# A change to a kernel

A Trainium2 kernel in Tile. Each change is traced through the code before it is run; then its result is given, and at the end why.

## The inputs

From the reference program:

~~~python
D_MODEL = 1024
BATCH = 1
SEQ = 1024
DEPTH = 1
ATT_GROUPS = ((128, 1), (512, 4), (2048, 16))
ATT_HEADS_PER_GROUP = 8
ATT_HEAD_DIM = 64
N_ATT_HEADS = len(ATT_GROUPS) * ATT_HEADS_PER_GROUP
ATT_QKV = N_ATT_HEADS * ATT_HEAD_DIM
ATT_WIDTH = ATT_HEADS_PER_GROUP * ATT_HEAD_DIM
ALIBI_MAX_EXP = 8.0
NEG_INF = -1e30
HGRN_EXPAND = 128
HGRN_HEADS = D_MODEL // HGRN_EXPAND
HGRN_KEY = HGRN_EXPAND
HGRN_VAL = D_MODEL // HGRN_HEADS
HGRN_FDIM = HGRN_HEADS * HGRN_KEY
HGRN_WIDTH = HGRN_HEADS * HGRN_VAL
HGRN_CHUNK = 64
D_FF = ((8 * D_MODEL + 3 * 256 - 1) // (3 * 256)) * 256
DEEPNORM_ALPHA = (2.0 * DEPTH) ** 0.25
DEEPNORM_BETA = (8.0 * DEPTH) ** -0.25
LN_EPS = 1e-5
RMS_EPS = 1e-6
IN_SPLITS = (ATT_QKV, ATT_QKV, ATT_QKV,
             HGRN_FDIM, HGRN_FDIM, HGRN_FDIM,
             HGRN_WIDTH, HGRN_WIDTH,
             D_MODEL, D_MODEL)
IN_COL_SCALE = (1.0, 1.0, DEEPNORM_BETA, 1.0, 1.0, 1.0, DEEPNORM_BETA, 1.0, 1.0, 1.0)
def setup_inputs(seed: int = 0) -> dict:
    key = jax.random.key(seed)
    ks = jax.random.split(key, 20)
    f32 = jnp.float32
    def nrm(k, shape, scale):
        return jax.random.normal(k, shape, f32) * scale
    x = nrm(ks[0], (BATCH, SEQ, D_MODEL), 1.0)
    ln_in_g = 1.0 + nrm(ks[1], (D_MODEL,), 0.02)
    ln_in_b = nrm(ks[2], (D_MODEL,), 0.02)
    piece_keys = jax.random.split(ks[3], len(IN_SPLITS))
    w_in = jnp.concatenate(
        [nrm(pk, (DEPTH, D_MODEL, c), (D_MODEL ** -0.5) * sc)
         for pk, c, sc in zip(piece_keys, IN_SPLITS, IN_COL_SCALE)], axis=-1)
    hgrn_lb = nrm(ks[4], (2, DEPTH + 1, HGRN_FDIM), 0.1)
    hgrn_norm_g = 1.0 + nrm(ks[5], (DEPTH, HGRN_VAL), 0.02)
    w_att_up = nrm(ks[6], (DEPTH, ATT_WIDTH, D_MODEL), ATT_WIDTH ** -0.5)
    w_hgrn_up = nrm(ks[7], (DEPTH, HGRN_WIDTH, D_MODEL), HGRN_WIDTH ** -0.5)
    w_o = nrm(ks[8], (DEPTH, D_MODEL, D_MODEL), (D_MODEL ** -0.5) * DEEPNORM_BETA)
    ln1_g = 1.0 + nrm(ks[9], (DEPTH, D_MODEL), 0.02)
    ln1_b = nrm(ks[10], (DEPTH, D_MODEL), 0.02)
    w_ffn_in = nrm(ks[11], (DEPTH, D_MODEL, 2 * D_FF), (D_MODEL ** -0.5) * DEEPNORM_BETA)
    w_ffn_out = nrm(ks[12], (DEPTH, D_FF, D_MODEL), (D_FF ** -0.5) * DEEPNORM_BETA)
    ln2_g = 1.0 + nrm(ks[13], (DEPTH, D_MODEL), 0.02)
    ln2_b = nrm(ks[14], (DEPTH, D_MODEL), 0.02)
    return {"x": x, "ln_in_g": ln_in_g, "ln_in_b": ln_in_b, "w_in": w_in,
            "hgrn_lb": hgrn_lb, "hgrn_norm_g": hgrn_norm_g,
            "w_att_up": w_att_up, "w_hgrn_up": w_hgrn_up, "w_o": w_o,
            "ln1_g": ln1_g, "ln1_b": ln1_b, "w_ffn_in": w_ffn_in, "w_ffn_out": w_ffn_out,
            "ln2_g": ln2_g, "ln2_b": ln2_b}
def setup_inputs(seed=0):
    import zlib
    import numpy as np
    out = dict(_drawn_inputs(seed))
    spreads = {}
    factors = {'hgrn_lb': 8.0,
     'hgrn_norm_g': 23.431,
     'ln1_g': 7.75,
     'ln1_b': 7.914,
     'ln2_g': 20.715,
     'ln2_b': 21.707,
     'w_att_up': 4.952}
    for name, (base, spread) in spreads.items():
        noise = np.random.default_rng([zlib.crc32(name.encode()), seed]).standard_normal(out[name].shape)
        drawn = base * np.exp(spread * noise) if base else spread * noise
        out[name] = __import__('jax').numpy.asarray(drawn.astype(out[name].dtype))
    for name, factor in factors.items():
        out[name] = (out[name] * factor).astype(out[name].dtype)
    return out
~~~

## The kernel

This version passes the check below. Parts that the changes do not touch are left out, as marked.

~~~python
import math
from contextlib import ExitStack
import numpy as np
import concourse.bass as bass
import concourse.tile as tile
from concourse import mybir
from concourse._compat import with_exitstack
F32 = mybir.dt.float32
F32R = mybir.dt.float32r
I32 = mybir.dt.int32
AF = mybir.ActivationFunctionType
OP = mybir.AluOpType
# ... lines 13 to 15 left out
D = 1024
T = 1024
KT = D // 128
HALF = 512
# ... lines 20 to 32 left out
def make_tables():
# ... lines 34 to 36 left out
    for tau in range(4):
# ... lines 38 to 40 left out
        parts.append(t)
    i, u = p // 32, p % 32
    m = np.zeros((128, 8, 4, 2), np.float32)
    for tt in range(8):
        tok = (128 * tt - 64 + p) % T
        m[p, tt, tok % 4, tok // 512] = 1.0
    parts.append(m.reshape(128, 64))
    c = np.arange(256)
    rel = 64 + p[:, None] - c[None]
    parts.append(np.where(np.abs(rel) <= 64, -np.abs(rel), NEG).astype(np.float32))
    c = np.arange(192)
    for h in range(2):
        s = 128 * h + 4 * u + i
        rel = s[:, None] - (c[None] + 64 * h)
        parts.append(np.where(np.abs(rel) <= 64, -4 * np.abs(rel), NEG).astype(np.float32))
    c = np.arange(128)
    for h in range(2):
        e, il = i // 2, i % 2
        rel = 32 * h + u[:, None] - (c % 64)[None]
        same = il[:, None] == (c // 64)[None]
        parts.append(np.where(same, -16 * np.abs(rel), NEG).astype(np.float32))
    half = p // 64
    parts.append(((p[:, None] <= p[None]) | (half[:, None] > half[None])).astype(np.float32))
    parts.append(((p % 64)[:, None] >= np.arange(64)[None]).astype(np.float32))
# ... lines 65 to 68 left out
class Block:
    evac_ahead = 1000
    def __init__(self, ctx, tc, x, ln_in_g, ln_in_b, w_in, hgrn_lb, hgrn_norm_g, w_att_up, w_hgrn_up,
# ... lines 72 to 76 left out
        self.wa, self.wr, self.wo = w_att_up[0], w_hgrn_up[0], w_o[0]
# ... lines 78 to 82 left out
        self.psum = ctx.enter_context(tc.tile_pool(name="psum", bufs=1, space=PSUM))
        self.cst = ctx.enter_context(tc.tile_pool(name="cst", bufs=1))
        self.tiny = ctx.enter_context(tc.tile_pool(name="tiny", bufs=1))
# ... lines 86 to 88 left out
        dram = ctx.enter_context(tc.tile_pool(name="dram", bufs=1, space=DRAM))
# ... lines 90 to 97 left out
        self.ahs_d = scratch("ahs", 8)
# ... lines 99 to 115 left out
    def consts(self):
# ... lines 117 to 119 left out
        def rest():
            nc.scalar.dma_start(tb[:, 128:192], self.tabs[:, 640:704])
            nc.scalar.dma_start(tb[:, 192:384], self.tabs[:, 1600:TABW])
        self.rest = rest
# ... lines 124 to 136 left out
    def columns(self, pool):
# ... lines 138 to 141 left out
        for k, names in enumerate(((("in", 0), ("in", 1)), (("1", 0), ("1", 1), self.lbw, self.ng))):
            rows, r = pool.tile([64, 128], F32, name=f"vrows{k}"), 0
            for z in names:
                src, n = (self.ln[z[0]][z[1]], 8) if isinstance(z, tuple) else (z, 32 if z is self.lbw else 1)
                nc.scalar.dma_start(rows[r:r + n, :], bass.AP(tensor=src.tensor, offset=src.offset,
                                                              ap=[[128, n], [1, 128]]))
                r += n
            parts.append((rows, r))
            yield
        for k, (rows, r) in enumerate(parts):
            ps = self.ps_sd()
            nc.tensor.transpose(ps[:, :r], rows[:r, :], self.ident[:r, :r])
# ... lines 154 to 158 left out
            yield
    def vec_bcast(self, pool, src, name):
        t = pool.tile([128, D], F32, name=name)
        self.nc.scalar.dma_start(t, bass.AP(tensor=src.tensor, offset=src.offset, ap=[[0, 128], [1, D]]))
        return t
    def stats(self, pool, y, tag):
        nc = self.nc
        st = self.tiny.tile([128, 2, 6], F32, name=f"bn{tag}", tag="bnst", bufs=3)
        for j in range(2):
            nc.vector.bn_stats(st[:, j, :], y[:, HALF * j:HALF * (j + 1)])
        mv = self.tiny.tile([128, 4], F32, name=f"mv{tag}", tag="bnmv", bufs=3)
        self.rstd(mv, st)
        return mv
    def rstd(self, mv, st):
        nc = self.nc
        nc.vector.bn_aggr(mv[:, 0:2], st)
        nc.vector.tensor_scalar(mv[:, 2:3], mv[:, 1:2], LN_EPS, None, op0=OP.add)
        nc.gpsimd.tensor_tensor(mv[:, 2:3], mv[:, 2:3], self.mhalf[:, 0:1], OP.pow)
    def split(self, hi, lo, src, eng_hi="act", eng_lo="pool", key=None):
        nc = self.nc
        ins = nc.scalar.copy(hi, src) if eng_hi == "act" else nc.vector.tensor_copy(hi, src)
        if key == "x":
            self.ordered("xhi", ins)
        elif key == "w":
            last = self.gates.pop(0)
            if last:
                self.behind(ins, last)
            key = None
        self.cast = ins.ins.name
        e = nc.gpsimd if eng_lo == "pool" else nc.vector
        ins = e.tensor_sub(lo, src, hi.bitcast(F32))
        if key:
            self.ordered(key, ins)
        return ins
# ... lines 193 to 212 left out
    def weights(self, w, r0, nk, c0, pool=None, bufs=2):
        nc, wp = self.nc, pool or self.wp
        raw = self.wraw.tile([128, nk, 128], F32, name="w_raw", tag="wraw", bufs=bufs)
        nc.sync.dma_start(raw, w[r0:r0 + 128 * nk, c0:c0 + 128].rearrange("(k p) c -> p k c", p=128))
        out = []
        for k0 in range(0, nk, 4):
            hi, lo = self.granules(pool)
            self.split(hi, lo, raw[:, k0:k0 + 4, :])
            out += [(hi[:, k, :], lo[:, k, :]) for k in range(4)]
        return out
    def mm3(self, ps, whi, wlo, xhi, xlo, first, last, **kw):
# ... lines 224 to 226 left out
        self.product = nc.tensor.matmul(ps, wlo, xhi, start=False, stop=last, **kw).ins.name
    def project(self, w, nk, c0, xhi, xlo, evac):
        self.project_many([(w, nk, c0, evac, self.weights(w, 0, nk, c0))], xhi, xlo)
    def project_many(self, jobs, xhi, xlo):
        for h in range(2):
            s = slice(HALF * h, HALF * (h + 1))
            for _, nk, _, evac, ws in jobs:
                ps = self.ps_pj()
                for k, (hi, lo) in enumerate(ws):
                    self.mm3(ps, hi, lo, xhi[:, k, s], xlo[:, k, s], k == 0, k == nk - 1)
                with self.tc.high_priority(offset=self.evac_ahead):
                    evac(h, ps)
# ... lines 239 to 249 left out
        self.xb[n] = [self.xp.tile([128, 4, HALF], F32R, name=f"x{n}{z}", tag=f"x{n}{z}", bufs=1) for z in ("hi", "lo")]
    def phase0(self, pool, work):
# ... lines 252 to 256 left out
        w21 = [self.half("v21") for _ in range(4)]
# ... lines 258 to 263 left out
        def load(n=1):
            for _ in range(n):
                tt = len(xs)
                xs.append(pool.tile([128, D], F32, name="xt", tag="xt", bufs=7))
                for h in range(2 if tt == 0 else 1):
                    s = slice(HALF * h, HALF * (h + 1)) if tt == 0 else slice(0, D)
                    self.queued(xs[tt][:, s], self.x[128 * tt:128 * (tt + 1), s])
        def stats(tt):
            st = self.tiny.tile([128, 2, 6], F32, name="bn0", tag="bnst", bufs=3)
            for j in range(2):
                dve(nc.vector.bn_stats(st[:, j, :], xs[tt][:, HALF * j:HALF * (j + 1)]))
            mv = self.mv0[:, tt, :]
            dve(nc.vector.bn_aggr(mv[:, 0:2], st))
# ... lines 277 to 282 left out
        def turn(tt, q, ks=range(4)):
# ... lines 284 to 299 left out
        def hi(name, k, src, b=None):
            z = self.xb[name][0][:, k, :]
            return act(z, src[k], AF.Copy if b is None else AF.Identity, **({} if b is None else {"bias": b}))
        def lo(name, k, src, b=None):
# ... lines 304 to 307 left out
        def run(n=1):
            for _ in range(n):
                next(work)
        cols = self.columns(pool)
        load(4)
        next(cols)
        run()
        load(2)
        run()
        load()
        run()
        stats(0)
        next(cols)
        next(cols)
        for tt in range(4):
# ... lines 323 to 344 left out
        load()
        for tt in range(4):
# ... lines 347 to 352 left out
        self.rest()
        strict = False
        for tt in range(4, 8):
# ... lines 356 to 381 left out
        diff = self.tiny.tile([128, 4], F32, name="diff", tag="bnmv", bufs=3)
        nc.gpsimd.tensor_sub(diff, self.col["bin"][:, 4:8], self.col["bin"][:, 0:4])
        run(2)
        self.forms("t3")
        for k in range(4):
            hi("t3", k, w11, diff[:, k:k + 1])
            last = lo("t3", k, w11, diff[:, k:k + 1])
        run(2)
        self.forms("b22")
        for k in range(4):
            hi("b22", k, w22, bias[1][k])
            lo("b22", k, w22, bias[1][k])
        run()
        for k in range(4):
            self.behind(nc.gpsimd.tensor_sub(w21[k], w21[k], z2[k]), last.ins.name)
        self.forms("t4")
        for k in range(4):
            hi("t4", k, w21)
            lo("t4", k, w21)
        for _ in cols:
            pass
    def residual(self, pool, vecs):
# ... lines 404 to 418 stand in the diff
            return ps
        if g == 1 and kind != "q":
            return ps.rearrange("p (s r) -> p r s", r=4)
        return ps.rearrange("p (u i r) -> p r i u", i=4, r=4)
    @staticmethod
    def order_dst(t, g, kind):
        if g == 0:
            return t
        if g == 1 and kind != "q":
            return t.rearrange("p (r s) -> p r s", r=4)
        return t.rearrange("p (r i u) -> p r i u", r=4, i=4)
    def plain(self, dst, g=0, kind="v"):
        nc = self.nc
        def evac(l, ps, add):
            t = self.evh()
            o, s = self.order_dst(t, g, kind), self.order_src(ps, g, kind)
            if add is None:
                nc.scalar.copy(o, s)
            else:
                self.left(nc.vector.tensor_tensor(o, self.order_src(add, g, kind), s, OP.add))
            nc.sync.dma_start(dst[:, HALF * l:HALF * (l + 1)], t)
        return evac
    def tanhs(self, dst):
        nc = self.nc
        def evac(l, ps, add):
# ... lines 444 to 448 left out
        return evac
    def silu2(self, dst):
        nc = self.nc
        def evac(l, ps, add):
# ... lines 453 to 459 left out
        return evac
    def tiles(self):
        out, units = [], []
        for i in range(4):
            for h in (2 * i, 2 * i + 1):
                d = self.hg_d[h]
                for n, col, f in (("t0", HF, self.tanhs), ("t1", HB, self.tanhs), ("q", HQ, self.silu2),
                                  ("v", HI, self.plain), ("g", HG, self.silu2)):
                    out.append((col + 128 * h, f(d[n])))
                units.append((len(out), h, self.hgrn_pre, self.hgrn_side))
            for g in (1, 2, 0):
                for kind, off in (("q", AQ), ("k", AK), ("v", AV)):
                    out.append((off + 512 * g + 128 * i, self.plain(self.at_d[i][kind, g], g, kind)))
                if g == 2:
                    units.append((len(out), i, self.att_pre, self.att_far))
            units.append((len(out), i, self.near_pre, self.att_near))
        for i in range(16):
            out.append((GA + 128 * i, self.tanhs(self.tg_d[i])))
        return out, units
    ORDER = (1, 2, 6, 5, 7, 3, 4)
    def leave(self, pair, p, ps, s, keep, k1, k5):
        (_, f), (_, h) = pair
        with self.tc.high_priority(offset=self.evac_ahead):
            if p in (1, 6):
                s["u"] = keep(ps, k1)
            elif p == 5:
                s["m5"] = keep(ps, k5)
# ... lines 487 to 502 left out
    def stream(self, tiles, pool):
        nc, tc = self.nc, self.tc
        self.cols = [c for c, _ in tiles]
# ... lines 506 to 509 left out
        after = {6: "a11", 7: "a21", 3: "a12", 4: "a22"}
        A, first = [{}, {}], {}
        for g in range(2):
            A[g]["a11"] = self.block(0, g, "a11")
        yield
        for g in range(2):
            first[g, 1] = self.block(1, g, "a11", pool)
        for g in range(2):
            A[g]["a12"] = self.block(0, g, "a12")
        yield
        for b in ("a21", "a22"):
            for g in range(2):
                A[g][b] = self.block(0, g, b)
        yield
        state = [[{}, {}], [{}, {}]]
        ready = {}
        def early(n):
            return tc.high_priority(offset=self.evac_ahead if n > 1 else 0)
        def sums(i):
# ... lines 529 to 531 left out
            a = A[g]
            with early(n):
                if p == 6:
                    a["s1"] = self.blk.tile([128, 4, 128], F32, name="ws1", tag=f"s1{g}", bufs=1)
                    self.behind(nc.vector.tensor_add(a["s1"], a["a21"], a["a22"]))
                    nc.vector.tensor_sub(a["a11"], a["s1"], a["a11"])
                    nc.gpsimd.tensor_sub(a["a21"], a["a22"], a["a11"])
                    a["s3"], a["s2"] = a["a21"], a["a11"]
                elif p == 3:
                    self.behind(nc.vector.tensor_sub(a["a12"], a["a12"], a["s2"]))
                    a["s4"] = a["a12"]
        def prep(i):
# ... lines 544 to 546 left out
            if n == 1 and p == 2:
                first[g, 2] = self.block(1, g, "a12", pool)
            with early(n):
                ready[i] = self.granules()
                self.split(*ready[i], first[g, p] if n == 1 and p < 3 else A[g][self.PRODUCTS[p][0]],
                           key="w" if i < 4 else None)
            if p in after and 4 * n + 4 < len(tiles):
                A[g][after[p]] = self.block(n + 1, g, after[p])
# ... lines 555 to 558 left out
        def keep(ps, tag):
            t = self.ws.tile([128, HALF], F32, name="wkeep", tag=tag, bufs=1)
            nc.scalar.copy(t, ps)
            return t
        for i in range(3):
            prep(i)
        yield
        for i, (n, g, p) in enumerate(seq):
# ... lines 567 to 581 left out
            self.leave(tiles[4 * n + 2 * g:4 * n + 2 * g + 2], p, ps, s, keep,
                       f"k{5 if (n, p) == (1, 1) else 1}{g}", f"k5{g}")
            yield 4 * n + 2 * g + 2 if p == 4 else 0
    def slot(self, n, name, shape=(T,), dt=F32):
# ... lines 586 to 618 left out
    def att_bias(self, j, g):
        c0, c1 = ((0, 256), (256, 640), (640, 896))[g]
        n, two = c1 - c0, [self.half("bias") for _ in range(2 if g == 1 else 1)]
# ... lines 622 to 632 left out
    FAR = [(s, 128, s, 0) for s in (2, 3, 4, 5, 8)] + [(2, 640, 5, 640), (3, 640, 8, 640), (4, 640, 9, 0)]
# ... lines 634 to 636 left out
    def att_far(self, j, qk):
# ... lines 638 to 644 left out
        tiles = {n: self.slot(n, "pf") for n in (2, 3, 4, 5, 8)}
        tiles[9] = self.smt.tile([128, 256], F32, name="pf", tag="pf", bufs=1)
# ... lines 647 to 650 left out
        def P2(r, hd):
            s1, _, s, o = self.FAR[2 * r + hd]
# ... lines 653 to 655 left out
        yield 2
        for r in range(4):
            pss = [self.ps_sd() for _ in range(2)]
# ... lines 659 to 666 left out
            if r % 2:
                yield 2
        v1, v2 = self.fetch(0, "v1", d["v", 1], True), self.fetch(1, "v2", d["v", 2])
        k2 = k2.rearrange("p (h r i m) -> p r i h m", h=2, r=4, i=4)
        for b in range(2):
            pss = [self.ps_sd().rearrange("p (t c) -> p t c", t=4) for _ in range(2)]
# ... lines 673 to 686 left out
        for r in range(4):
            for hd in range(2):
                s1, _, s2, _ = self.FAR[2 * r + hd]
                for h in range(2):
                    c = 2 * r + h
                    if s1 == s2:
# ... lines 693 to 703 left out
        yield 2
        V1 = self.turned(v1.rearrange("p (k d) -> p k d", k=8), lambda kt: v1[:, 128 * kt:128 * kt + 128])
        self.turned(V2, lambda kt: V2[:, kt, :])
        yield 2
# ... lines 708 to 723 left out
        yield 1
        turn1(2)
        turn2(0)
        yield 1
# ... lines 728 to 731 left out
        yield 2
# ... lines 733 to 756 left out
        yield -1
    def to_rows0(self, perm, src):
# ... lines 759 to 765 left out
        for n, name in enumerate(("N12r", "L12r")):
# ... lines 767 to 770 left out
            out.append(self.att_small(name))
# ... lines 772 to 776 left out
    def att_near(self, j, pre):
# ... lines 778 to 782 left out
        yield 1
        P = []
        def rows(tt, hd):
# ... lines 786 to 789 left out
        for b in range(4):
            pss = [self.ps_sd().rearrange("p (t c) -> p t c", t=2) for _ in range(2)]
            P.append(self.slot((3, 4, 5, 8)[b], "p0", (2, 2, 256)))
# ... lines 793 to 815 left out
            for hd in range(2):
                for tt in (2 * b, 2 * b + 1):
                    for p, z in rows(tt, hd):
                        nc.scalar.activation(z, z, AF.Exp, bias=N0[p, hd, tt:tt + 1], scale=QSCALE,
                                             accum_out=L0[p, hd, tt:tt + 1])
            if b % 2:
                yield 2
# ... lines 823 to 836 left out
        yield 2
        kw = dict(skip_group_check=True)
        def tile(tt, hd):
            return P[tt // 2][:, hd, tt % 2, :]
        for b in range(4):
# ... lines 842 to 848 left out
            if b % 2:
                yield b
# ... lines 851 to 862 left out
        for kt in range(8):
            c = 128 * (kt % 4)
            todo.append((kt, O[kt // 4], c + (64 if kt == 0 else 0), c + 128, kt, 192 if kt == 0 else 128))
            t = kt + 1
            todo.append((kt, O[t % 8 // 4], 128 * (t % 4), 128 * (t % 4) + (64 if t == 8 else 128), t % 8, 0))
# ... lines 868 to 882 left out
        yield -1
# ... lines 884 to 914 left out
    def hgrn_dir(self, h, d, st):
        nc = self.nc
        ga, gb, gna = (z[:, d, h:h + 1] for z in (self.ga, self.gb, self.gna))
        t3 = st[f"t{d}"].rearrange("p (c i) -> p c i", i=128)
        q3 = st["q"].rearrange("p (c i) -> p c i", i=128)
        A = st["fa"][:, HALF * d:HALF * d + HALF].rearrange("p (c i) -> p c i", i=64)
        B = self.slot(7 + d, "fb", (8, 66))
        if d == 0:
            nc.gpsimd.memset(A[:, :, 0:1], 0.0)
            nc.gpsimd.memset(B[:, :, 65:66], 0.0)
            nc.scalar.activation(A[:, :, 1:64], t3[:, :, 65:128], AF.Identity, bias=gb, scale=ga)
            nc.scalar.activation(B[:, :, 0:65], t3[:, :, 0:65], AF.Identity, bias=gb, scale=ga)
        else:
            nc.gpsimd.memset(A[:, :, 63:64], 0.0)
            nc.gpsimd.memset(B[:, :, 0:1], 0.0)
            nc.scalar.activation(A[:, :, 0:63], t3[:, :, 0:63], AF.Identity, bias=gb, scale=ga)
# ... lines 931 to 936 left out
        scan(A, 64, d == 1)
# ... lines 938 to 943 left out
        yield
        for c in (slice(0, 4), slice(4, 8)):
            nc.vector.reciprocal(qd[:, c, far], A[:, c])
# ... lines 947 to 949 left out
        nc.vector.scalar_tensor_tensor(qd[:, :, far], q3[:, :, far], CQ, A, op0=OP.mult, op1=OP.mult)
        nc.vector.scalar_tensor_tensor(qd[:, :, near], q3[:, :, near], CQ, qd[:, :, near], op0=OP.mult, op1=OP.mult)
        st["qd", d], st["ki", d] = qd, t3
        dec = st["dec", d] = self.smt.tile([128, 3, 8], F32, name="dec", tag="dec", bufs=4)
        nc.gpsimd.tensor_copy(dec[:, 0, :], A[:, :, 63 if d == 0 else 0])
        nc.gpsimd.tensor_copy(dec[:, 1, :], B[:, :, 0 if d == 0 else 65])
        nc.gpsimd.tensor_mul(dec[:, 2, :], dec[:, 0, :], dec[:, 1, :])
    def hgrn_keys(self, st, d):
        nc, out = self.nc, []
        for b in (0, 1) if d == 0 else (1, 0):
            pt, kT = self.ps_sd(), self.half3("hkT")
            for k in range(4):
                nc.tensor.transpose(pt[:, 128 * k:128 * (k + 1)], st["ki", d][:, 4 * b + k, :], self.ident)
            nc.scalar.copy(kT, pt.rearrange("p (k c) -> p k c", k=4))
            out.append(kT)
        return out
    def hgrn_states(self, st, d, kT, vT):
        nc, dec = self.nc, st["dec", d]
# ... lines 968 to 970 left out
        for b in range(2):
            ps = self.ps_sd().rearrange("p (k c) -> p k c", k=4)
            part = [(jj, c, cs[4 * b + jj + 1]) for jj, c in enumerate(cs[4 * b:4 * b + 4]) if c != cs[-1]]
            for jj, c, _ in part:
# ... lines 975 to 989 left out
    def hgrn_scores(self, st, b):
        nc = self.nc
        px = self.ps_sd().rearrange("p (k c) -> p k c", k=4)
        py = self.ps_sd()[:, :256].rearrange("p (k c) -> p k c", k=4)
        N_, F_ = slice(0, 64), slice(64, 128)
        for jj in range(4):
            c = 4 * b + jj
            kf, qf, kb, qb = (st[n, d][:, c, :] for d in range(2) for n in ("ki", "qd"))
# ... lines 998 to 1010 left out
    def hgrn_out(self, st, b, am, vT, S):
        nc = self.nc
        po = self.ps_sd().rearrange("p (k c) -> p k c", k=4)
        for jj in range(4):
            c = 4 * b + jj
            terms = [(am[:, jj, :], vT[:, c, :])]
            if c > 0:
                terms.append((st["qd", 0][:, c, :], S[0][:, c, :]))
            if c < 7:
                terms.append((st["qd", 1][:, c, :], S[1][:, c, :]))
# ... lines 1021 to 1023 left out
        sq, on = self.half3("hsq"), self.half3("hon")
# ... lines 1025 to 1030 left out
    def hgrn_side(self, h, st):
        nc = self.nc
        v = self.fetch(5, "hv", self.hg_d[h]["v"])
        st["fa"] = self.slot(6, "fa")
        for d in range(2):
            for _ in self.hgrn_dir(h, d, st):
                yield 1
            if d == 0:
                yield 1
        sg = self.fetch(8, "hg", self.hg_d[h]["g"])
        yield 1
        vT = self.turned(v.rearrange("p (k d) -> p k d", k=8), lambda c: v[:, 128 * c:128 * c + 128])
        k0 = self.hgrn_keys(st, 0)
        yield 3
        S = {0: self.hgrn_states(st, 0, k0, vT)}
        k1 = self.hgrn_keys(st, 1)
        yield 3
        S[1] = self.hgrn_states(st, 1, k1, vT)
        yield 3
        am = [self.hgrn_scores(st, b) for b in range(2)]
        yield -2
        on = [self.hgrn_out(st, b, am[b], vT, S) for b in range(2)]
        yield 2
# ... lines 1054 to 1060 left out
    def pool(self, name, side="left"):
        return self.tc.tile_pool(name=name, bufs=1, side=side, reuse_waits="tile")
    def load_split(self, pool, src, hi, lo):
        raw = pool.tile([128, T], F32, name="st_raw", tag="st", bufs=4)
        self.nc.sync.dma_start(raw, src)
        self.split(hi, lo, raw)
    def phase1(self):
        tiles, units = self.tiles()
        blkpool, wspool, xpool = (self.pool(n, "right") for n in ("blk", "ws1", "xT"))
        self.blk, self.ws, self.xp = (z.__enter__() for z in (blkpool, wspool, xpool))
# ... lines 1071 to 1074 left out
        self.sm = self.evp = side.enter_context(self.pool("sm"))
        self.smt = side.enter_context(self.pool("smt"))
        self.pad(self.smt, SMT_PAD)
        self.cst1 = side.enter_context(self.pool("cst1"))
# ... lines 1079 to 1082 left out
        self.slp = side.enter_context(self.pool("slp"))
        there, wait, pre, now, late, free = 0, 0, None, None, -4, True
        for k in work:
            there = k or there
            if now:
                wait -= 1
                if wait <= 0:
                    w = next(now, None)
                    if w is None:
                        now = None
                    free = free or w is None or w < 0
                    wait = abs(w or 0)
            if units and there >= units[0][0]:
                n, i, fetch, rest = units[0]
                if free and pre is None:
                    pre = fetch(i)
                if now is None:
                    now, wait, free = rest(i, pre), 1, False
                    pre, units = None, units[1:]
            elif not units and not now:
                if late < 0:
                    pass
                elif late == 0:
                    side.close()
                    self.attp, self.stp, resp = (self.pool(z) for z in ("attp", "stp", "resp"))
                    ap, self.sp, self.evp = (z.__enter__() for z in (self.attp, self.stp, resp))
                    self.ap = ap
                    self.ah, self.al = (ap.tile([128, 4, T], F32R, name=f"att_{z}", tag=z, bufs=1) for z in ("hi", "lo"))
                elif late % 6 == 4 and late <= 22:
                    i = late // 6
                    self.load_split(self.sp, self.att_d[i], self.ah[:, i, :], self.al[:, i, :])
                late += 1
# ... lines 1115 to 1127 stand in the diff
            self.wrpool = self.pool("wr", "right")
            self.wraw = self.wrpool.__enter__()
            self.wspool = self.pool("ws", "right")
            self.ws = self.wspool.__enter__()
            self.rawpool = self.pool("rawp", "right")
            self.rawp = self.rawpool.__enter__()
            self.recp = self.pool("recp")
            rp = self.recp.__enter__()
            self.rh, self.rl = (rp.tile([128, KT, T], F32R, name=n) for n in ("rec_hi", "rec_lo"))
            mpool = self.pool("mp", "right")
            mp = mpool.__enter__()
            m0 = [self.rawp.tile([128, 2, HALF], F32, name=f"mT0{k}", tag="fraw", bufs=4) for k in range(4)]
            m1 = mp.tile([128, KT, HALF], F32, name="mT1")
            def mrow(k, h):
                return m1[:, k, :] if h else m0[k // 2][:, k % 2, :]
            sp = self.sp
            def tgate(i):
                t = sp.tile([128, T], F32, name="tg", tag="st", bufs=4)
                nc.sync.dma_start(t, self.tg_d[i])
                return t
            for d in range(8):
                t = tgate(d)
                def evac(h, ps, d=d, t=t):
                    s = slice(HALF * h, HALF * (h + 1))
                    nc.vector.scalar_tensor_tensor(mrow(d, h), t[:, s], 1.0, ps, op0=OP.add, op1=OP.mult)
                self.load_split(sp, self.rec_d[d], self.rh[:, d, :], self.rl[:, d, :])
                self.project(self.wa, 4, 128 * d, self.ah, self.al, evac)
# ... lines 1155 to 1179 stand in the diff
            raws = []
            def follow():
                mpool.__exit__(None, None, None)
                self.ffn_pools()
                self.again = {n: self.ffn_again(n) for n in ("b22", "t3")}
            def rest(t, y):
                with self.tc.high_priority(offset=2 * self.evac_ahead if t == 7 else 0):
                    mv = self.stats(yp, y, "1")
                    if t == 7:
                        nc.vector.tensor_scalar(y[:, 0:HALF], y[:, 0:HALF], mv[:, 0:1], mv[:, 2:3], op0=OP.subtract,
                                                op1=OP.mult)
                        self.normalise(yp, y[:, HALF:D], y[:, HALF:D], mv)
                    else:
                        self.normalise(yp, y, y, mv)
                    self.h1_blocks(yp, t, y, w11, last=t >= 3, then=follow if t == 7 else None)
                nc.scalar.dma_start(self.n1_d[t], y)
            for t in range(8):
                ms = []
                for k0 in (0, 4):
                    mh, ml = self.granules()
                    tk = slice(128 * (t % 4), 128 * (t % 4) + 128)
                    if t < 4:
                        for k in (0, 2):
                            self.split(mh[:, k:k + 2, :], ml[:, k:k + 2, :], m0[(k0 + k) // 2][:, :, tk],
                                       eng_lo="dve" if t == 0 and k0 else "pool")
                    else:
                        self.split(mh, ml, m1[:, k0:k0 + 4, tk])
                    ms += [(mh[:, k, :], ml[:, k, :]) for k in range(4)]
                y = yp.tile([128, D], F32, name="y1", tag="y1", bufs=2)
                nc.sync.dma_start(y, self.ahs_d[t])
                def half(hh, y=y, ms=ms, t=t):
                    ps = self.ps_pj()
                    for k, (mh, ml) in enumerate(ms):
                        whi, wlo = (z[:, k, :] for z in wo[hh])
                        self.mm3(ps, mh, ml, whi, wlo, k == 0, k == KT - 1)
# ... lines 1215 to 1221 left out
                if t == 1:
                    second[0](1)
                    rest(0, second[1])
                half(1)
                if t in (5, 6):
                    raws.append(self.ffn_raws(t - 5))
                if t == 6:
                    raws.append(self.ffn_raws(2, self.wraw, "wraw", 2))
                if t == 7:
                    self.first_groups = [self.wino_project(raws[f], lambda *a, f=f: self.first_evac[f](*a), 1 + f)
                                         for f in range(3)]
                    for g in self.first_groups:
                        next(g)
                rest(t, y)
    PRODUCTS = {5: ("s1", "t1"), 1: ("a11", "b11"), 2: ("a12", "b21"), 6: ("s2", "t2"), 3: ("s4", "b22"),
                7: ("s3", "t3"), 4: ("a22", "t4")}
    def h1_blocks(self, pool, t, y, w11, last=False, then=None):
# ... lines 1239 to 1241 left out
        def put(name, v):
            hi, lo = self.xb[name]
            self.split(hi[:, :, c], lo[:, :, c], v,
                       eng_lo="dve" if last else "pool")
# ... lines 1246 to 1269 left out
            nc.vector.scalar_tensor_tensor(t1[:, k, :], ps[k], gc[:, k:k + 1], w11[k][:, c], op0=OP.mult,
                                           op1=OP.subtract)
        b22 = scaled(1, self.transposed(y, 1), (0, 1, 2, 3) if t < 7 else (0, 2))
        put("t1", t1)
        nc.vector.tensor_sub(t2, b22, t1)
        put("t2", t2)
        later(0, "b22", b22)
        t3 = tmp()
        for k in range(4):
            nc.vector.scalar_tensor_tensor(t3[:, k, :], t2[:, k, :], bc[:, k:k + 1], w11[k][:, c], op0=OP.subtract,
                                           op1=OP.subtract)
        later(1, "t3", t3)
        if then:
            then()
        t4 = tmp()
        hi, lo = (z[:, :, c].bitcast(F32) for z in self.xb["b21"])
        nc.vector.tensor_sub(t4, hi, t2)
        nc.vector.tensor_add(t4, t4, lo)
        later(2, "t4", t4)
    def wino_a(self, A, name):
        nc = self.nc
        how = {"s1": ("a21", "a22", OP.add, nc.vector), "s2": ("s1", "a11", OP.subtract, nc.vector),
# ... lines 1292 to 1303 stand in the diff
        banks = {}
        def product(n, bank, first):
            a, b = self.PRODUCTS[n]
            hi, lo = self.granules()
            self.split(hi, lo, self.wino_a(A, a))
            xhi, xlo = self.xb[b]
            if first:
                banks[bank] = self.ps_pj() if ahead > 1 and bank != 2 or not ahead and bank == 2 else self.ps_sd()
            ps = banks[bank]
            for k in range(4):
                self.mm3(ps, hi[:, k, :], lo[:, k, :], xhi[:, k, :], xlo[:, k, :], first and k == 0, k == 3,
                         skip_group_check=True)
            return ps
        def keep(ps, pool=None, tag="wkeep", bufs=3):
            with self.tc.high_priority(offset=self.evac_ahead):
                t = (pool or self.ws).tile([128, D if pool else HALF], F32, name="wkeep", tag=tag, bufs=bufs)[:, :HALF]
                nc.scalar.copy(t, ps)
            return t
        def out(i, l, ps, add):
            with self.tc.high_priority(offset=self.evac_ahead):
                evac(i, l, ps, add)
        if not ahead:
            m5 = keep(product(5, 2, True))
            yield
        m1 = keep(product(1, 1, True))
        c11 = product(2, 3, True)
        if ahead:
            yield
# ... lines 1332 to 1338 stand in the diff
        out(0, 1, product(3, 2, False), u2)
        out(1, 1, product(7, 1, False), m5)
        yield
        out(1, 0, product(4, 1, False), None)
    def ffn_raws(self, f, pool=None, tag="fraw", bufs=4, after=None):
        out = []
        for c in (128 * f, D_FF + 128 * f):
            r = (pool or self.rawp).tile([128, KT, 128], F32, name="f_raw", tag=tag, bufs=bufs)
            ins = self.nc.sync.dma_start(r, self.wfi[:, c:c + 128].rearrange("(k p) c -> p k c", p=128))
            if after:
                self.behind(ins, after)
            out.append(r)
        return out
    def ffn_pools(self):
        self.abpool, self.fgpool = (self.pool(n, "right") for n in ("abp", "fg"))
        self.abp, self.fg = (z.__enter__() for z in (self.abpool, self.fgpool))
    def ffn_again(self, n):
        out = []
        for k in (0, 2):
            r = self.fg.tile([128, 2, HALF], F32, name="t_raw", tag="fgh" if k else "fgl", bufs=2)
            out.append((k, r, self.nc.sync.dma_start(r, self.td[("b22", "t3", "t4").index(n)][:, k:k + 2, :]).ins.name))
        return out
    def ffn_in(self):
        nc, fg = self.nc, self.fg
# ... lines 1363 to 1369 stand in the diff
            self.xb["t4"] = [hb.tile([128, 4, HALF], F32R, name=f"xt4{z}") for z in ("hi", "lo")]
            acts = [None] * NF
            def evac_of(f):
                c = acts[f] = fp.tile([128, T], F32, name="fc", tag="fc", bufs=4)
                th = fp.tile([128, T], F32, name="fth", tag="fth", bufs=2)
                def gate(s):
                    nc.scalar.activation(th[:, s], c[:, s], AF.Tanh, scale=0.5)
                    nc.vector.scalar_tensor_tensor(th[:, s], th[:, s], 1.0, c[:, s], op0=OP.add, op1=OP.mult)
                def evac(i, l, ps, add):
                    s = slice(HALF * l, HALF * (l + 1))
                    if i == 0:
                        nc.vector.tensor_add(c[:, s], add, ps)
                        if l or f > 2:
                            gate(s)
                        return
                    if not l and f < 3:
                        gate(s)
                    u = ps
                    if add is not None:
                        u = add
                        nc.vector.tensor_add(u, u, ps)
                    nc.vector.scalar_tensor_tensor(c[:, s], th[:, s], 0.5, u, op0=OP.mult, op1=OP.mult)
                    if l == 0 or f % 2:
                        nc.sync.dma_start(self.gd[4 if l else 1 + f % 2][:, f // 2], c[:, s])
                return evac
            def sums(f):
                a11, a21, a12, a22 = (acts[f - 1 + i][:, HALF * l:HALF * (l + 1)] for i in range(2) for l in range(2))
                t = fg.tile([128, T], F32, name="fs", tag="fgl", bufs=2)
                s4 = fg.tile([128, T], F32, name="fs4", tag="fgh", bufs=2)[:, 0:HALF]
                s1, s2 = (t[:, HALF * i:HALF * (i + 1)] for i in range(2))
                nc.vector.tensor_add(s1, a21, a22)
                nc.vector.tensor_sub(a21, a11, a21)
                nc.vector.tensor_sub(s2, s1, a11)
                nc.vector.tensor_sub(s4, a12, s2)
                for p, z in ((5, s1), (6, s2), (7, a21), (3, s4)):
                    nc.sync.dma_start(self.gd[p][:, f // 2], z)
            def vecs(v):
                t = self.abp.tile([128, D], F32, name="ab", tag="ab", bufs=2)
                nc.scalar.dma_start(t, bass.AP(tensor=v.tensor, offset=v.offset, ap=[[0, 128], [1, D]]))
                ab.append(t)
            self.first_evac = [evac_of(f) for f in range(3)]
            b22_load = self.again["b22"][1][2]
            for n in ("b22", "t3", "t4"):
                hi, lo = self.xb[n]
                for k, r, _ in self.again[n] if n in self.again else self.ffn_again(n):
# ... lines 1415 to 1427 stand in the diff
                if f % 2 == 0:
                    sums(f - 1)
                next(grp)
                held = grp
                if f == 3:
                    for v in self.ln["1"]:
                        vecs(v)
                if 5 <= f < 21 and f % 2:
                    t = f // 2 - 2
                    n = fp.tile([128, D], F32, name="res", tag="fc", bufs=4)
                    nc.sync.dma_start(n, self.n1_d[t])
                    nc.vector.scalar_tensor_tensor(n, n, ALPHA, ab[0], op0=OP.mult, op1=OP.mult)
                    nc.vector.scalar_tensor_tensor(n, ab[1], ALPHA, n, op0=OP.mult, op1=OP.add)
                    nc.scalar.dma_start(self.ahs_d[t], n)
            self.first_rows = []
            for f in range(6):
                p, tag, n = (self.rawp, "fraw", 4) if f < 4 else (self.abp, "ab", 2)
                r = p.tile([128, D], F32, name="w_rows", tag=tag, bufs=n)
                nc.sync.dma_start(r, self.wfo[256 * f:256 * f + 128, :])
                self.first_rows.append(r)
            next(held, None)
            sums(NF - 1)
        for z in (self.fpool, self.fgpool, self.h1p, self.attp):
            z.__exit__(None, None, None)
    def ffn_out(self):
        nc, NP = self.nc, NF // 2
        with ExitStack() as es:
            fob = es.enter_context(self.pool("fob"))
            def place(z, f, dt=F32):
                return fob.tile([128, HALF], dt, name=f"w{z}_{f}", tag=f"w{z}_{f}", bufs=1)
            EARLY = len(self.first_rows)
            W = {(z, f): place(z, f) for z in ("11", "21", "12", "22") for f in range(NP) if z[0] == "2" or f >= EARLY}
            for f, t in enumerate(self.first_rows):
                W["11", f], W["12", f] = t[:, 0:HALF], t[:, HALF:D]
            Y = [fob.tile([128, D], F32, name=f"y{t}") for t in range(8)]
            bn = [fob.tile([128, 2, 6], F32, name=f"st{t}") for t in range(8)]
            g2, b2 = (fob.tile([128, D], F32, name=n) for n in ("g2", "b2"))
            def load(z, f):
                i, k = int(z[0]) - 1, int(z[1]) - 1
                r = 128 * (2 * f + i)
                self.queued(W[z, f], self.wfo[r:r + 128, HALF * k:HALF * (k + 1)])
# ... lines 1469 to 1479 left out
            for n, z in enumerate(order):
                todo.setdefault(n + NP - EARLY if z[0] != "last" or z[1] < EARLY else 5 * NP + z[1], []).append(z)
            def acts(p, f):
                while len(raws) < 3 and pairs:
                    q, k, m = pairs.pop(0)
                    n = min(2, NP - k)
                    raws[q, k] = (self.wraw, self.wraw, self.abp)[m].tile(
# ... lines 1487 to 1492 left out
            def pair(src):
                n = src.shape[1]
                hi, lo = (self.ws.tile([128, HALF], F32R, name=f"g{tag}", tag=tag, bufs=3)[:, :n]
                          for tag in ("wsum", "wkeep"))
                self.split(hi, lo, src, eng_lo="dve", key="sums")
                return hi, lo
            def weights(src):
                hi, lo = (z.rearrange("p k c -> p (k c)") for z in self.granules())
                self.split(hi, lo, src, eng_lo="dve", key="sums")
                return hi, lo
            def extra(z, f):
                b = {k: W.get((k, f)) for k in ("11", "12", "21", "22")}
                if z == "last":
                    last[f] = place("11", f, F32R), place("12", f, F32R)
                    self.split(*last[f], b["21"], eng_lo="dve", key="sums")
# ... lines 1508 to 1513 left out
            def prep(i):
# ... lines 1515 to 1519 left out
                while loaded < min(len(loads), 4 + 3 * i // 2):
                    load(*loads[loaded])
                    loaded += 1
                src = t2s[f] if p == 6 else W[{1: "11", 2: "21", 5: "11", 7: "12", 3: "22"}[p], f]
                ready[i] = a, weights(src)
# ... lines 1525 to 1555 left out
            def end(t, now):
                finish(t)
                if t < 6:
                    stores.append((now + 3, t))
# ... lines 1560 to 1566 left out
            for i, (p, f) in enumerate(seq):
# ... lines 1568 to 1570 left out
                if p in (1, 6) and 4 <= f < 8:
                    t = f if p == 6 else f - 4
                    self.queued(Y[t], self.ahs_d[t])
                if p == 5 and f < 2:
                    t, v = (g2, b2)[f], self.ln["2"][f]
                    self.queued(t, bass.AP(tensor=v.tensor, offset=v.offset, ap=[[0, 128], [1, D]]))
# ... lines 1577 to 1588 left out
            def load4(c):
                if c < len(chunks):
                    (g, f), n = chunks[c], min(4, NP - chunks[c][1])
                    pool, bufs = ((self.wraw, 2), (self.wraw, 2), (self.abp, 1))[c % 3]
# ... lines 1593 to 1631 left out
def kernel(**inputs):
# ... lines 1633 to 1636 left out
    for name in _INS + ["tabs"]:
        a = make_tables() if name == "tabs" else np.ascontiguousarray(inputs[name])
        arrays[f"in_{name}_dram"] = a
        args.append(nc.dram_tensor(f"in_{name}_dram", a.shape, mybir.dt.from_np(a.dtype), kind="ExternalInput").ap())
    args.append(nc.dram_tensor("out_0_dram", (1, T, D), F32, kind="ExternalOutput").ap())
# ... lines 1642 to 1645 left out
~~~

## The check

Each version is built for the chip and then run in the instruction-level simulator with its race detector on. The run must end, and the outputs must be finite and agree with the reference within bounds. A version can fail by a data race, a semaphore race, a deadlock, NaN or inf, wrong values, a read of memory that it has not written, or a refusal by the build. The simulator fills memory that was never written with NaN and refuses most reads of bytes that still belong to an earlier tile. Tile gives a tile its slot at its first write; tiles of one tag take their slots in the order in which the code first writes them, while other ready work may be reordered; a deadlock over slots is found when the kernel is built.

## Change 1, to the kernel above

~~~diff
--- before.py
+++ after.py
@@ -404,15 +404,24 @@
         nc = self.nc
         g, b = self.ln["in"]
         gb, bb = self.vec_bcast(vecs, g, "ginb"), self.vec_bcast(vecs, b, "binb")
+        rows = []
+        def load(tt):
+            rows.append(pool.tile([128, D], F32, name="a0", tag="st", bufs=4))
+            nc.sync.dma_start(rows[tt], self.x[128 * tt:128 * (tt + 1), :])
+        load(0)
+        yield
         for tt in range(8):
-            a = pool.tile([128, D], F32, name="a0", tag="st", bufs=4)
-            nc.sync.dma_start(a, self.x[128 * tt:128 * (tt + 1), :])
+            if tt:
+                nc.scalar.dma_start(self.ahs_d[tt - 1], rows[tt - 1])
+            if tt < 7:
+                load(tt + 1)
+            a = rows[tt]
             mv = self.mv0[:, tt, :]
             nc.scalar.activation(a, a, AF.Identity, bias=mv[:, 3:4], scale=mv[:, 2:3])
             nc.vector.scalar_tensor_tensor(a, a, ALPHA, gb, op0=OP.mult, op1=OP.mult)
             nc.vector.scalar_tensor_tensor(a, bb, ALPHA, a, op0=OP.mult, op1=OP.add)
-            nc.scalar.dma_start(self.ahs_d[tt], a)
             yield
+        nc.scalar.dma_start(self.ahs_d[7], rows[7])
     @staticmethod
     def order_src(ps, g, kind):
         if g == 0:
@@ -1115,13 +1124,15 @@
         assert late > 23, late
         for z in (resp, xpool, wspool, blkpool):
             z.__exit__(None, None, None)
-    def wo_chunk(self, hl, c, by="pool"):
+    def wo_chunk(self, wo, c):
         nc, wp = self.nc, self.wp
-        hi, lo = hl
         raw = self.wraw.tile([128, KT, 128], F32, name="w_raw", tag="wraw", bufs=2)
         nc.sync.dma_start(raw, self.wo[:, 128 * c:128 * c + 128].rearrange("(k p) c -> p k c", p=128))
         s = slice(128 * (c % 4), 128 * (c % 4) + 128)
-        self.split(hi[:, :, s], lo[:, :, s], raw, eng_lo=by)
+        def split():
+            hi, lo = wo[c // 4]
+            self.split(hi[:, :, s], lo[:, :, s], raw, eng_lo="dve")
+        return split
     def phase2(self):
         nc = self.nc
         with ExitStack() as es:
@@ -1155,25 +1166,35 @@
             wo = [[mp.tile([128, KT, HALF], F32R, name=f"wo0{n}") for n in ("hi", "lo")]]
             rows = self.pool("rows")
             rs = self.residual(sp, rows.__enter__())
+            ahead = self.weights(self.wr, 0, KT, 0)
+            next(rs)
+            split = None
             for d in range(8):
                 t = tgate(8 + d)
+                ws = ahead
+                if d < 7:
+                    ahead = self.weights(self.wr, 0, KT, 128 * (d + 1))
                 next(rs)
+                if d == 1:
+                    wo.append([self.ap.tile([128, KT, HALF], F32R, name=f"wo1{n}", tag=n, bufs=1) for n in ("hi", "lo")])
+                if split:
+                    split()
+                c = d // 2 + 4 * (d % 2)
+                split = self.wo_chunk(wo, c)
                 def evac(h, ps, d=d, t=t):
                     s = slice(HALF * h, HALF * (h + 1))
                     nc.vector.scalar_tensor_tensor(t[:, s], t[:, s], 1.0, ps, op0=OP.add, op1=OP.mult)
                     nc.vector.tensor_add(mrow(d, h), mrow(d, h), t[:, s])
-                self.project(self.wr, KT, 128 * d, self.rh, self.rl, evac)
-                if d == 1:
-                    wo.append([self.ap.tile([128, KT, HALF], F32R, name=f"wo1{n}", tag=n, bufs=1) for n in ("hi", "lo")])
-                if d:
-                    self.wo_chunk(wo[1 - d % 2], d // 2 + (0 if d % 2 else 3), "dve")
+                self.project_many([(self.wr, KT, 128 * d, evac, ws)], self.rh, self.rl)
+            split()
+            for _ in rs:
+                pass
             for z in (rows, self.recp, self.stp):
                 z.__exit__(None, None, None)
             self.h1p = self.pool("h1p")
             hp = self.h1p.__enter__()
             self.xb = {n: [hp.tile([128, 4, HALF], F32R, name=f"x{n}{z}") for z in ("hi", "lo")]
                        for n in ("t1", "b11", "b21", "t2")}
-            self.wo_chunk(wo[1], 7, "dve")
             yp = es.enter_context(self.pool("yp"))
             w11 = [(yp if k < 3 else self.ws).tile([128, HALF], F32, name="w11", tag=f"w11{k}" if k < 3 else "wsum",
                                                    bufs=1 if k < 3 else 3) for k in range(4)]
@@ -1292,12 +1313,13 @@
                "s3": ("a11", "a21", OP.subtract, nc.gpsimd), "s4": ("a12", "s2", OP.subtract, nc.vector)}
         if name not in A:
             a, b, op, e = how[name]
-            A[name] = o = A["sum"]()
+            A[name] = o = A[{"s3": "a11", "s4": "a12"}[name]] if A["early"] and name > "s2" else A["sum"]()
             e.tensor_tensor(o, A[a], A[b], op)
         return A[name]
     def wino_project(self, raws, evac, ahead=0):
         nc = self.nc
         A = {"sum": lambda: self.ws.tile([128, 4, 128], F32, name="wsum", tag="wsum", bufs=3)}
+        A["early"] = ahead > 0
         for i, r in enumerate(raws):
             for j in range(2):
                 A[f"a{i + 1}{j + 1}"] = r[:, 4 * j:4 * j + 4, :]
@@ -1332,7 +1354,8 @@
         out(0, 0, c11, m1)
         if ahead:
             m5 = keep(product(5, 2, True))
-            u2 = keep(product(6, 1, False), *((self.abp, "ab", 2) if ahead < 3 else ()))
+            u2 = keep(product(6, 1, False), *((self.abp, "ab", 2) if ahead < 3 else (self.hb, "u2", 1)))
+            self.wino_a(A, "s4")
             yield
         else:
             u2 = keep(product(6, 1, False))
@@ -1363,7 +1386,7 @@
         self.fpool = self.pool("ffn", "right")
         fp = self.fpool.__enter__()
         with ExitStack() as es:
-            hb = es.enter_context(self.pool("h1b"))
+            hb = self.hb = es.enter_context(self.pool("h1b"))
             for n, tag in (("b22", "hi"), ("t3", "lo")):
                 t = self.ap.tile([128, 2, 4, HALF], F32R, name=f"x{n}", tag=tag, bufs=1)
                 self.xb[n] = [t[:, i] for i in range(2)]
@@ -1415,13 +1438,13 @@
                     self.split(hi[:, k:k + 2, :], lo[:, k:k + 2, :], r, eng_lo="dve")
             ab = []
             held, *rest, grp = self.first_groups
-            for g in (held, *rest) * 2 + (held,):
+            for g in self.first_groups + [held, *rest, held]:
                 next(g, None)
             held = rest[0]
             for f in range(2, NF):
                 if f > 2:
                     grp = self.wino_project(nxt, evac_of(f))
-                next(grp)
+                    next(grp)
                 if f + 1 < NF:
                     nxt = self.ffn_raws(f + 1, after=b22_load if f == 2 else None)
                 next(held, None)
~~~

### Trace

1. Hunks in order.
- `residual`: becomes load-one-ahead. It adds the list `rows`, an extra first `yield`, a store of row tt-1 one trip later, and a final store of row 7. Tag "st", 4 slots of 4 KiB.
- `wo_chunk`: loads into tag "wraw" (2 slots) and returns a closure that splits later into `wo[c // 4]`.
- `phase2`: weights fetched one trip ahead, chunk splits one trip late, `wo[1]` appended at d == 1 before the projection, chunk 7 no longer split after `h1p` opens.
- `wino_a`: s3 and s4 may overwrite a11 and a12 when `A["early"]`.
- `wino_project`: the u2 of ahead == 3 goes to `self.hb` tag "u2", and s4 is formed early.
- `ffn_in`: `self.hb` is set. The third group is stepped once before the loop, and trip f = 2 loses one `next(grp)`.

2. Generator count of `residual`. There is one yield after `load(0)` and eight in the loop. The caller does one `next(rs)`, eight in the d loop, then `for _ in rs`. At d=0 the body loads row 1 and computes row 0. At d=4 it stores row 3, loads row 5 and computes row 4. At d=7 it stores row 6, skips the load and computes row 7, and the drain stores row 7. All eight `ahs_d` rows are written before `nc.sync.dma_start(y, self.ahs_d[t])` is traced, and Tile tracks those DRAM tiles.

3. Do four "st" slots suffice? First writes run row0, t8, row1, t9, row2, and so on. In program order at `tgate(8 + d)`, row d and row d-1 are live and t of the previous trip is finished by its evac, which makes 3. At `load(tt + 1)` row d-1 has just been stored, leaving row d, t, row d+1: 3 again. No tile needs a release that depends on its own write. `gb` and `bb` sit in `rows`, which exits after the drain.

4. "wraw", 2 slots. The order is W0, W1, C0, W2, C1, W3. `weights` traces its split at once, so a W raw is free in program order after the call. C0 stays live across W2, for 2 in total. W2's split is traced, then `split()` frees C0, then C1 loads. The last chunk raw is split by the trailing `split()` before any pool closes. Two slots are enough.

5. Granules. `ahead` for d+1 is written before the matmuls of d, so up to 4 pairs (2 per 8-k weight) are wanted at once. The slot count is in left-out lines. Suppose it is smaller: could this lock? A cast for W(d+1) would wait for the release of W(d)'s granules, that is for the matmuls of d. Those need W(d)'s granules, `rh`/`rl`, a pj bank and an evac that reads `t` and `mrow`. None of these reads W(d+1) or the chunk raws, so there is no cycle among data and slots, and ready matmuls may be placed ahead of a cast that has no slot.

6. Chunk indices. `c = d // 2 + 4 * (d % 2)` gives 0, 4, 1, 5, 2, 6, 3, 7. All eight are covered, `s` uses c % 4, and the half is c // 4. Chunk 4's split is traced at d=2, while `wo.append` ran at d=1, so `wo[1]` exists. Its slot is attp "hi"/"lo", 16 KiB as for `ah`/`al` ([4,1024] against [8,512] fp32). The last reader of `ah` is the `self.wa` projection loop, traced earlier. Inside the closure `c`, `raw` and `s` are locals of the call, so the later loop variable does not change them.

7. `project_many` unpacks `_, nk, _, evac, ws`. The passed tuple `(self.wr, KT, 128 * d, evac, ws)` fits, and `ws` was taken from `ahead` before it was replaced: d=0 uses columns 0, d=7 uses columns 896.

8. In-place sums. Order for an early group: product 1 (a11), product 2 (a12), s1, s2 = s1 - a11, then s4 = a12 - s2 over a12, and at product 7 s3 = a11 - a21 over a11. Is a11 or a12 read later under its old meaning? Remaining products are 3 (s4), 7 (s3) and 4 (a22); none reads them. The pending reads of a12 by the product 2 split are tracked, so the write waits. Output and first input coincide exactly, element for element, in SBUF, on VectorE for s4 and GpSimd for s3. The key test `name > "s2"` picks only s3 and s4, and the dictionary is indexed only then.

9. Step counts. Before the loop each group has had one `next`. The new list is g0, g1, g2, g0, g1, g0. So g0 reaches its end, g1 stands after products 3 and 7, and g2 after 5 and 6. At f=2 `next(held, None)` finishes g1, then `next(grp)` runs g2's products 3 and 7. With the first `next(grp)` now inside `if f > 2`, g2 loses none and repeats none.

10. "wkeep", 3 slots: m1 of g0, g1, g2 fill it. Each second stage evacuates its own m1 first (`out(0, 0, c11, m1)`), then takes m5. After g2's second stage the three m5 are live, exactly 3. g0's next stage consumes its m5. u2 of g0 and g1 take the two "ab" slots and u2 of g2 takes "u2". "wsum" holds s1 and s2 briefly. The early s4 ends s2's life within the stage, so three groups do not pile up there.

11. PSUM. ahead 1 uses sd for banks 1, 3, 2; ahead 2 and 3 use pj for 1 and 3, sd for 2. After g2's new stage the sd banks live are g0's 1 and 2, g1's 2, g2's 2: 4 (g0's bank 3 was freed by its `out(0, 0)`). Before, the peak was 3. The pj banks at the first yields number four. If sd had only 3 slots, g2's product 5 would wait on g0's product 3, which may be traced later. The bufs lines are left out. With 8 banks and four pj needed, sd can have at most four, and four exactly covers the need. This remains the least certain place.

12. Activation tiles. g2's early `out(0, 0)` writes `c` of f=2, the third of 4 "fc" slots. `th` for f<3 is first written by `gate` at out(0,1), so "fth" order is unchanged: th0, th1, then th2 after g0 is done.

13. Space. "u2" adds [128, D] fp32, 4 KiB. FFN stage: h1p 64, attp 32, h1b 20, wraw 8, ws 12, rawp 16, abp 12, fg 16, ffn 24, which is 204 KiB plus the resident pools. The `residual` stage that already builds has attp 32, stp 16, recp 64, wraw 8, ws 12, rawp 16, mp 48, rows 8, which is 204 plus the same pools. The new total equals a peak that fits.

14. `self.hb` is assigned at the head of `ffn_in`. The only `keep` that names it runs in g2's second stage, inside that `with`, and its last reader is out(0,1) at f=2, before the stack closes. `b22`, `t3` and `t4` are not read by products 5 or 6, which use t1 and t2.

15. Weighing: no certain fault was found. The riskiest new access is g2's product 5 taking a fourth sd bank, relieved by `out(0, 0, c11, m1)` of g0 if the hidden count is four; next is the in-place s4, closed by product 2 having been traced first. A pass is forecast, with a slot deadlock as the main alternative.

Verdict before the run: it passes the check (chance of passing: 84 in 100).

### Result

The version passed the check. It also gave the right result on a Trainium2 chip.

## Why change 1 passed

A near version deadlocked:

~~~text
DeadlockException: Deadlock detected!
Tile f_raw_14088 (needed by I-14089, InstDMACopy from kernel.py::1368) is waiting for a slot of tag 'fraw' of pool 'rawp' (bufs=4); all of that tag's slots are held by f_raw_13425, f_raw_13427, f_raw_13538, f_raw_13540.
Tile wsum_13967 (needed by I-13968, InstTensorTensor from kernel.py::1317) is waiting for a slot of tag 'wsum' (without tag= or offset=, a tile's tag is its name) of pool 'ws' (bufs=3); all of that tag's slots are held by wsum_13883, wsum_13925, wsum_13946.
[cut]
~~~

From that version to this one:

~~~diff
--- before.py
+++ after.py
@@ -1314,5 +1314,5 @@
         if name not in A:
             a, b, op, e = how[name]
-            A[name] = o = A["sum"]()
+            A[name] = o = A[{"s3": "a11", "s4": "a12"}[name]] if A["early"] and name > "s2" else A["sum"]()
             e.tensor_tensor(o, A[a], A[b], op)
         return A[name]
@@ -1320,4 +1320,5 @@
         nc = self.nc
         A = {"sum": lambda: self.ws.tile([128, 4, 128], F32, name="wsum", tag="wsum", bufs=3)}
+        A["early"] = ahead > 0
         for i, r in enumerate(raws):
             for j in range(2):
@@ -1355,4 +1356,5 @@
             m5 = keep(product(5, 2, True))
             u2 = keep(product(6, 1, False), *((self.abp, "ab", 2) if ahead < 3 else (self.hb, "u2", 1)))
+            self.wino_a(A, "s4")
             yield
         else:
~~~

The place most likely to break is tag "wsum", with three slots. When `self.first_groups` are all stepped before any runs product 3, each group forms s1 and s2. In the near version s2 stays live until s4 = a12 - s2, which `wino_a` forms only inside product 3. The second stages of the first two groups leave two s2 tiles, the third adds its s1, and its s2 needs a fourth slot. The message fits: `wsum_13967`, written by the `InstTensorTensor` of `wino_a`, waits while `wsum_13883`, `wsum_13925` and `wsum_13946` hold the tag. By the id spacing (42, 21, 21) these are likely s2, s2, s1, with the third s2 waiting; the message does not name them. The s4 that would free a slot writes "wsum" later in code order, so nothing is released. The 'fraw' wait is likely a consequence, since the held raw tiles are read by products not yet run.

`self.wino_a(A, "s4")` before the `yield` ends s2 within its stage, and `A["early"] and name > "s2"` puts s4 over a12, so it takes no slot. Forming s4 early is not enough by itself: with s4 formed early but kept in "wsum", the s4 tiles of the first two groups and the third group's s1 would fill the three slots, and its s2 would wait again (not run). The overwrite is sound because product 2 has already been traced and no later product reads a12. The rule is the stated slot order of one tag, confirmed by the message.

The trace in hindsight. The forecast was right. Step 10 decided it: "The early s4 ends s2's life within the stage, so three groups do not pile up there". Step 8 closed the overwrites of a12 and a11. Step 10 did not count the version without the early s4, where the third group needs a fourth "wsum" slot. Steps 5 and 11 rested on left-out slot counts, for the granules and for the sd banks. The build settles both: neither locked. The recount of step 11 gives four live sd banks (two of the first group, one each of the others), and step 13 gives 204 against 204 KiB, both as stated.

To carry over. When a change runs more generator groups ahead before any of them finishes, count per tag the tiles each group still holds at its yield, plus those the last group needs during its stage, against `bufs`. If a result is computed early to free an operand, check also that its own destination takes no slot of that tag and that the overwritten operand has no later reader.
